# A change to a kernel

A Trainium2 kernel in Tile. Each change is traced through the code before it is run; then its result is given, and at the end why.

## The inputs

From the reference program:

~~~python
D_MODEL = 2048
BATCH = 1
SEQ = 256
DEPTH = 1
CHUNK = 64
D_MIX = D_MODEL
D_ATTN = D_MIX // 2
D_POOL = D_MIX - D_ATTN
HEAD_DIM = 128
N_HEADS = D_ATTN // HEAD_DIM
POOL_WINDOWS = (2, 4, 8, 16)
N_POOL_GROUPS = len(POOL_WINDOWS)
POOL_GROUP_DIM = D_POOL // N_POOL_GROUPS
D_FF = ((8 * D_MODEL // 3 + 127) // 128) * 128
Q_BLOCK = 128
N_MOD = 9
D_IN_PROJ = 3 * D_ATTN + N_HEADS + D_POOL
EPS = 1e-6
kernel_name = "hybrid_fox_pool_macaron_block"
_drawn_inputs = setup_inputs
def setup_inputs(seed: int = 0) -> dict:
    key = jax.random.key(seed)
    ks = jax.random.split(key, 20)
    L = DEPTH
    return {
        "x": _nrm(ks[0], (BATCH, SEQ, D_MODEL), 1.0),
        "c": _nrm(ks[1], (BATCH, D_MODEL), 1.0),
        "w_ada": _nrm(ks[2], (L, D_MODEL, N_MOD * D_MODEL), 0.5 * D_MODEL ** -0.5),
        "b_ada": _nrm(ks[3], (L, N_MOD * D_MODEL), 0.02),
        "ffn1_norm_g": 1.0 + _nrm(ks[4], (L, D_MODEL), 0.05),
        "ffn1_w_in": _nrm(ks[5], (L, D_MODEL, 2 * D_FF), D_MODEL ** -0.5),
        "ffn1_w_out": _nrm(ks[6], (L, D_FF, D_MODEL), D_FF ** -0.5),
        "mix_norm_g": 1.0 + _nrm(ks[7], (L, D_MODEL), 0.05),
        "w_in": _nrm(ks[8], (L, D_MODEL, D_IN_PROJ), D_MODEL ** -0.5),
        "b_forget": jax.random.uniform(ks[9], (L, N_HEADS), jnp.float32, 1.0, 4.0),
        "q_norm_g": 1.0 + _nrm(ks[10], (L, HEAD_DIM), 0.05),
        "k_norm_g": 1.0 + _nrm(ks[11], (L, HEAD_DIM), 0.05),
        "pool_w": _nrm(ks[12], (L, N_POOL_GROUPS, POOL_GROUP_DIM, POOL_GROUP_DIM), POOL_GROUP_DIM ** -0.5),
        "pool_scale": 1.0 + _nrm(ks[13], (L, D_POOL), 0.1),
        "w_out": _nrm(ks[14], (L, D_MIX, D_MODEL), D_MIX ** -0.5),
        "ffn2_norm_g": 1.0 + _nrm(ks[15], (L, D_MODEL), 0.05),
        "ffn2_w_in": _nrm(ks[16], (L, D_MODEL, 2 * D_FF), D_MODEL ** -0.5),
        "ffn2_w_out": _nrm(ks[17], (L, D_FF, D_MODEL), D_FF ** -0.5),
        "final_norm_g": 1.0 + _nrm(ks[18], (D_MODEL,), 0.05),
    }
def setup_inputs(seed=0):
    import zlib
    import numpy as np
    out = dict(_drawn_inputs(seed))
    spreads = {}
    factors = {'b_ada': 2.884,
     'ffn1_norm_g': 7.48,
     'mix_norm_g': 5.109,
     'q_norm_g': 8.0,
     'k_norm_g': 8.0,
     'pool_scale': 2.864,
     'ffn2_norm_g': 7.303}
    for name, (base, spread) in spreads.items():
        noise = np.random.default_rng([zlib.crc32(name.encode()), seed]).standard_normal(out[name].shape)
        drawn = base * np.exp(spread * noise) if base else spread * noise
        out[name] = __import__('jax').numpy.asarray(drawn.astype(out[name].dtype))
    for name, factor in factors.items():
        out[name] = (out[name] * factor).astype(out[name].dtype)
    return out
~~~

## The kernel

This version passes the check below.

~~~python
from contextlib import ExitStack
import numpy as np
import concourse.bass as bass
import concourse.tile as tile
from concourse import mybir
from concourse._compat import with_exitstack
from concourse.masks import make_identity
F32 = mybir.dt.float32
F32R = mybir.dt.float32r
AF = mybir.ActivationFunctionType
ALU = mybir.AluOpType
AX = mybir.AxisListType
P = 128
SEQ = 256
D = 2048
KD = D // P
FF = 5504
KF = FF // P
NH = 8
HD = 128
UT = 8
UN = UT * P
AHEAD, RAW, RADA = 3, 5, 2
SETTLE = 1
LAG = 3
GROUP = 3
RATE1, RATE_OUT1, RATE2 = (0.42, 0.33), (0.36, 0.36), (0.39, 0.2)
RATE_K0, RATE_KQ, RATE_V, RATE_U, RATE_OUT = ((r, r) for r in (0.1, 0.5, 0.25, 0.1, 0.38))
FIRST2 = 8
WINDOWS = (2, 4, 8, 16)
EPS = 1e-6
NEG = -3.0e38
QSCALE = float(HD) ** -0.5
PAD = 16
SH1, SC1, G1, SH2, SC2, G2, SH3, SC3, G3 = range(9)
V_ADA = 0
V_N1, V_N2, V_N3, V_NF = 144, 160, 176, 192
V_PS = 208
V_Q, V_K = 216, 217
V_BF = 218
V_END = 219
@with_exitstack
def block_kernel(ctx, tc, order, xT, cvec, wada, wts, wf, vecs, out):
    nc = tc.nc
    const = ctx.enter_context(tc.tile_pool(name="const", bufs=1))
    big = ctx.enter_context(tc.tile_pool(name="big", bufs=1))
    wpool = ctx.enter_context(tc.tile_pool(name="wpool", bufs=1))
    work = ctx.enter_context(tc.tile_pool(name="work", bufs=2))
    psum = ctx.enter_context(tc.tile_pool(name="psum", bufs=4, space=bass.MemoryType.PSUM))
    def mm_tile():
        return psum.tile([P, 512], F32, tag="mm", name="mm", bufs=4)
    def sm_tile():
        return psum.tile([P, 512], F32, tag="sm", name="sm", bufs=4)
    def pair_tile(shape, dt, name):
        return big.tile(shape, dt, tag="pair", name=name, bufs=44)
    crow1 = wpool.tile([1, D], F32, tag="ada", name="crow1", bufs=RADA)
    nc.sync.dma_start(out=crow1, in_=cvec)
    xs = [const.tile([P, 4, SEQ], F32, name=f"x{i}") for i in range(4)]
    for i in range(4):
        nc.sync.dma_start(out=xs[i], in_=xT[:, 4 * i : 4 * i + 4, :])
    x = [xs[d // 4][:, d % 4, :] for d in range(KD)]
    vec = const.tile([P, V_END], F32, name="vec")
    nc.sync.dma_start(out=vec, in_=vecs)
    ones = const.tile([P, P], F32, name="ones")
    nc.vector.memset(ones, 1.0)
    ident = const.tile([P, P], F32, name="ident")
    make_identity(nc, ident)
    eps_t = const.tile([P, 1], F32, name="eps_t")
    nc.vector.memset(eps_t, EPS)
    mod = [const.tile([P, KD], F32, name=f"mod{s}") for s in range(9)]
    crow = const.tile([P, D], F32, name="crow")
    def ada(section, t):
        r = wpool.tile([P, D], F32, tag="ada", name="ada", bufs=RADA)
        nc.sync.dma_start(out=r, in_=wada[section * KD + t])
        def product():
            nc.vector.scalar_tensor_tensor(
                out=r, in0=r, scalar=1.0, in1=crow, op0=ALU.mult, op1=ALU.mult,
                accum_out=mod[section][:, t : t + 1],
            )
        return product
    def bias_ada(s):
        return vec[:, V_ADA + s * KD : V_ADA + (s + 1) * KD]
    todo = []
    begun = []
    chains = []
    state = {"loaded": 0, "split": 0, "at": UT, "piece": -1, "cur": None, "credit": 0.0, "rate": RATE1}
    ready = []
    def plan_sections(*sections):
        todo.extend((s, t, None) for s in sections for t in range(KD))
    def load_one():
        s, t, then = todo.pop(0)
        begun.append((s, t, state["piece"], ada(s, t), then))
    def end_one():
        _, _, _, product, then = begun.pop(0)
        product()
        if then:
            then()
    def later(*steps):
        chains.append(list(steps))
    def step_chains(most=None):
        if most is None:
            for c in chains:
                c.pop(0)()
            chains[:] = [c for c in chains if c]
        else:
            while len(chains) > most:
                for f in chains.pop(0):
                    f()
    def wanted(p, section, tile_):
        return p[0] == section and (tile_ is None or p[1] == tile_)
    def finish(section, tile_=None):
        while any(wanted(p, section, tile_) for p in todo):
            if len(begun) == RADA:
                end_one()
            load_one()
        while any(wanted(p, section, tile_) for p in begun):
            end_one()
    raws, halves = [], []
    def load_piece():
        if state["loaded"] < wts.shape[0]:
            raw = wpool.tile([P, UN], F32, tag="raw", name="raw", bufs=RAW)
            nc.sync.dma_start(out=raw, in_=wts[state["loaded"]])
            raws.append(raw)
            state["loaded"] += 1
    def split_high():
        if raws:
            wh = wpool.tile([P, UN], F32R, tag="wh", name="wh", bufs=AHEAD + 1)
            nc.scalar.copy(out=wh, in_=raws[0])
            halves.append((raws.pop(0), wh))
    def split_low():
        if halves:
            raw, wh = halves.pop(0)
            wl = wpool.tile([P, UN], F32R, tag="wl", name="wl", bufs=AHEAD)
            nc.vector.tensor_sub(out=wl, in0=raw, in1=wh.bitcast(F32))
            ready.append((wh, wl))
    def next_piece():
        state["piece"] += 1
        if not ready:
            split_low()
        state["cur"] = ready.pop(0)
        state["at"] = 0
        split_high()
        split_low()
        load_piece()
        state["credit"] += state["rate"][0 if todo and todo[0][0] in (SC1, SH1, SC3, SH3) else 1]
        if state["credit"] >= 1.0 and todo and len(begun) < RADA:
            state["credit"] -= 1.0
            load_one()
        state["credit"] = min(state["credit"], 2.0)
        step_chains()
        if begun and state["piece"] - begun[0][2] >= LAG:
            end_one()
    def next_tiles(*tiles):
        n = len(tiles)
        order.extend(tiles)
        if state["at"] == UT:
            next_piece()
        a = state["at"]
        state["at"] += n
        return tuple(w[:, a * P : (a + n) * P] for w in state["cur"])
    def mm3(out_ap, hk, tile_, start, stop, shared=False):
        wh, wl = next_tiles(tile_)
        nc.tensor.matmul(out_ap, lhsT=wh, rhs=hk[:, 0, :], start=start, stop=False, skip_group_check=shared)
        nc.tensor.matmul(out_ap, lhsT=wh, rhs=hk[:, 1, :], start=False, stop=False, skip_group_check=shared)
        nc.tensor.matmul(out_ap, lhsT=wl, rhs=hk[:, 0, :], start=False, stop=stop, skip_group_check=shared)
    def inverse_root(r, v, n, guess, rest):
        def first():
            nc.scalar.activation(guess, v, AF.Abs_reciprocal_sqrt, scale=1.0 / n, bias=eps_t)
        def newton():
            nc.vector.scalar_tensor_tensor(out=rest, in0=v, scalar=n * EPS, in1=guess, op0=ALU.add, op1=ALU.mult)
            nc.vector.scalar_tensor_tensor(out=rest, in0=rest, scalar=-0.5 / n, in1=guess, op0=ALU.mult, op1=ALU.mult)
            nc.vector.scalar_tensor_tensor(out=r, in0=rest, scalar=1.5, in1=guess, op0=ALU.add, op1=ALU.mult)
        return first, newton
    class Stats:
        def __init__(self):
            self.acc = None
            self.parts = None
        def add(self, d):
            t = {}
            def square():
                t["sq"] = work.tile([P, SEQ], F32, tag="act", name="sq", bufs=3)
                nc.scalar.activation(t["sq"], x[d], AF.Square)
            def total():
                if d == KD - 1:
                    self.last = t["sq"]
                elif self.acc is None:
                    self.acc = work.tile([P, SEQ], F32, tag="gf", name="acc", bufs=3)
                    nc.vector.tensor_copy(out=self.acc, in_=t["sq"])
                else:
                    nc.vector.tensor_add(out=self.acc, in0=self.acc, in1=t["sq"])
            later(square, total)
            if d == KD - 1:
                step_chains(0)
        def rms_row(self, meanwhile=None):
            st = sm_tile()
            parts = self.parts or (self.acc, self.last)
            for i, part in enumerate(parts):
                nc.tensor.matmul(st[:, :SEQ], lhsT=ones, rhs=part, start=i == 0, stop=i == len(parts) - 1)
            self.row = work.tile([P, SEQ], F32, tag="rrow", name="rrow", bufs=1)
            guess, rest = (work.tile([P, SEQ], F32, tag="hu", name=n, bufs=3) for n in ("guess", "rest"))
            for step in inverse_root(self.row, st[:, :SEQ], D, guess, rest):
                step()
            if meanwhile:
                meanwhile()
            return self.row
    def make_h(d, rrow, a_col, b_col):
        u = work.tile([P, SEQ], F32, tag="hu", name="hu", bufs=3)
        nc.vector.scalar_tensor_tensor(out=u, in0=x[d], scalar=a_col, in1=rrow, op0=ALU.mult, op1=ALU.mult)
        h = big.tile([P, 2, SEQ], F32R, tag="h", name="h", bufs=16)
        def high():
            nc.scalar.activation(h[:, 0, :], u, AF.Identity, bias=b_col)
        def low():
            nc.vector.scalar_tensor_tensor(
                out=h[:, 1, :], in0=u, scalar=b_col, in1=h[:, 0, :].bitcast(F32), op0=ALU.add, op1=ALU.subtract
            )
        return h, high, low
    scales = {s: const.tile([P, KD], F32, name=f"a{s}") for s in (SC1, SC2, SC3)}
    shifts = {s: const.tile([P, KD], F32, name=f"b{s}") for s in (SC1, SC2, SC3)}
    def scale_shift(s_sc, s_sh, v_norm, c):
        a, b = scales[s_sc][:, c], shifts[s_sc][:, c]
        g = vec[:, v_norm : v_norm + KD][:, c]
        nc.vector.tensor_add(out=a, in0=mod[s_sc][:, c], in1=bias_ada(s_sc)[:, c])
        nc.vector.scalar_tensor_tensor(out=a, in0=a, scalar=1.0, in1=g, op0=ALU.add, op1=ALU.mult)
        nc.vector.tensor_add(out=b, in0=mod[s_sh][:, c], in1=bias_ada(s_sh)[:, c])
    def gate(s, factor):
        g = const.tile([P, KD], F32, name=f"g{s}")
        def column(d):
            finish(s, d)
            c = slice(d, d + 1)
            nc.vector.tensor_scalar(
                out=g[:, c], in0=mod[s][:, c], scalar1=bias_ada(s)[:, c], scalar2=factor, op0=ALU.add, op1=ALU.mult
            )
            return g[:, c]
        return column
    def swiglu(ab, j, g):
        t = {}
        def act():
            t["s"] = work.tile([P, SEQ], F32, tag="act", name="silu", bufs=3)
            nc.scalar.activation(t["s"], ab[:, :SEQ], AF.Silu)
        def product():
            t["g"] = work.tile([P, SEQ], F32, tag="gf", name="gf", bufs=3)
            nc.vector.tensor_mul(out=t["g"], in0=ab[:, SEQ:512], in1=t["s"])
            g[j] = pair_tile([P, 2, SEQ], F32R, f"g{j}")
        def high():
            nc.scalar.copy(out=g[j][:, 0, :], in_=t["g"])
        def low():
            nc.vector.tensor_sub(out=g[j][:, 1, :], in0=t["g"], in1=g[j][:, 0, :].bitcast(F32))
        return act, product, high, low
    def preload_root(after):
        warm = work.tile([P, 1], F32, tag="warm", name="warm")
        nc.scalar.activation(warm, after, AF.Square)
        nc.scalar.activation(warm, warm, AF.Abs_reciprocal_sqrt, bias=1.0)
    def ffn_in(name, h_of, is_ready, group):
        spill, g, finished = {}, [None] * KF, []
        done, visits = [0] * KF, 0
        while min(done) < KD:
            n_ready = max(done)
            while n_ready < KD and is_ready(n_ready):
                n_ready += 1
            j = done.index(min(done))
            if done[j] == n_ready:
                h_of(n_ready)
                n_ready += 1
            if n_ready == KD and visits % 2:
                j = done.index(max(n for n in done if n < KD))
            visits += 1
            n = group if visits == 1 else 1
            pairs, ks = range(j, j + n), range(done[j], n_ready)
            done[j : j + n] = [n_ready] * n
            pts = {j: mm_tile() for j in pairs}
            for k, j, half in (
                [(k, j, half) for k in ks for j in pairs for half in range(2)] if n > 1
                else [(k, j, half) for half in range(2) for k in ks]
            ):
                mm3(
                    pts[j][:, half * SEQ : (half + 1) * SEQ], h_of(k), (name, k, half * KF + j),
                    k == ks[0] and not (n > 1 and half), k == ks[-1], shared=n > 1,
                )
            for j in pairs:
                if ks[0] > 0:
                    nc.vector.tensor_add(out=spill[j], in0=pts[j], in1=spill[j])
                if ks[-1] == KD - 1:
                    step_chains(2)
                    later(*swiglu(pts[j] if ks[0] == 0 else spill[j], j, g))
                    finished.append(j)
                elif ks[0] == 0:
                    spill[j] = pair_tile([P, 512], F32, f"spill{j}")
                    if len(ks) == 1 and j % 5 == 4:
                        nc.vector.tensor_copy(out=spill[j], in_=pts[j])
                    else:
                        nc.scalar.copy(out=spill[j], in_=pts[j])
        step_chains(0)
        preload_root(g[finished[-1]][:, 0, :1].bitcast(F32))
        return g, finished
    def residual_out(name, tiles, numbers, gate_of, after=None, late=None):
        st = Stats()
        pts, gates = {}, {}
        def product(d, ks):
            if d not in pts:
                pts[d], gates[d] = mm_tile(), gate_of(d)
            for i in ks:
                mm3(pts[d][:, :SEQ], tiles[numbers[i]], (name, numbers[i], d), i == 0, i == len(numbers) - 1)
        def end(d):
            nc.vector.scalar_tensor_tensor(
                out=x[d], in0=pts[d][:, :SEQ], scalar=gates[d], in1=x[d], op0=ALU.mult, op1=ALU.add
            )
            st.add(d)
            if after:
                after(d)
        n = len(numbers)
        first = 0
        if late:
            n_late, make = late
            product(0, range(n - n_late))
            make()
            product(1, range(n - n_late))
            for d in range(2):
                product(d, range(n - n_late, n))
                end(d)
            first = 2
        for d in range(first, KD):
            product(d, range(n))
            end(d)
        return st
    def modulated(s_sc, s_sh, v_norm, rrow_of):
        begun_h, rest, whole = {}, {}, {}
        def start(k, wait=True):
            c = slice(k, k + 1)
            begun_h[k], high, low = make_h(k, rrow_of(), scales[s_sc][:, c], shifts[s_sc][:, c])
            if wait:
                rest[k] = [high, low]
                later(lambda: go_on(k, 1), lambda: go_on(k, 0))
            else:
                high()
                rest[k] = [low]
        def go_on(k, left):
            while len(rest[k]) > left:
                rest[k].pop(0)()
            if not rest[k]:
                whole.setdefault(k, state["piece"])
        def modulation(k):
            scale_shift(s_sc, s_sh, v_norm, slice(k, k + 1))
            if rrow_of() is not None:
                start(k)
        def can_start(k):
            return not any(p[:2] in ((s_sc, k), (s_sh, k)) for p in todo + begun)
        def h_of(k):
            finish(s_sc, k)
            finish(s_sh, k)
            for i in range(k, min(k + 3, KD)):
                if i not in begun_h and can_start(i):
                    start(i, False)
                    if i == k:
                        go_on(i, 0)
            for i in (k, k + 1):
                if i in rest:
                    go_on(i, 0)
            return begun_h[k]
        def is_ready(k):
            if k in begun_h:
                return k in whole and state["piece"] - whole[k] >= SETTLE
            return can_start(k)
        for k in range(KD):
            todo.append((s_sc, k, None))
            todo.append((s_sh, k, (lambda k=k: modulation(k))))
        return h_of, is_ready
    by_hand = (mybir.EngineType.DVE, mybir.EngineType.Activation, mybir.EngineType.SP, mybir.EngineType.PE)
    hand = ExitStack()
    hand.enter_context(tc.manual_schedule(engines=set(by_hand)))
    rows = {}
    h1_of, ready1 = modulated(SC1, SH1, V_N1, lambda: rows.get(1))
    plan_sections(G1)
    h2_of, ready2 = modulated(SC2, SH2, V_N2, lambda: rows.get(2))
    plan_sections(G2)
    h3_of, ready3 = modulated(SC3, SH3, V_N3, lambda: rows.get(3))
    plan_sections(G3)
    st = Stats()
    sq4 = [big.tile([P, 2, SEQ], F32, tag="h", name=f"sq{i}", bufs=16) for i in range(8)]
    for i in range(4):
        pt = mm_tile()
        nc.tensor.matmul(pt, lhsT=ones[:1, :], rhs=crow1[:, i * 512 : (i + 1) * 512], start=True, stop=True)
        nc.scalar.activation(crow[:, i * 512 : (i + 1) * 512], pt, AF.Silu)
        for j in range(2):
            nc.scalar.activation(sq4[2 * i + j], xs[i][:, 2 * j : 2 * j + 2, :], AF.Square)
    preload_root(sq4[7][:, 0, :1])
    for i in range(1, 8):
        nc.vector.tensor_add(out=sq4[0], in0=sq4[0], in1=sq4[i])
    st.parts = (sq4[0][:, 0, :], sq4[0][:, 1, :])
    load_one()
    end_one()
    load_one()
    for _ in range(RAW):
        load_piece()
    load_one()
    rows[1] = st.rms_row(end_one)
    h1_of(0)
    load_one()
    step_chains(0)
    for i in range(AHEAD):
        split_high()
        if i:
            split_low()
            load_piece()
    state["credit"] = 1.0
    g, numbers = ffn_in("ffn1_in", h1_of, ready1, 1)
    gate1 = gate(G1, 0.5)
    state["rate"] = RATE_OUT1
    wfc = pair_tile([P, KD, NH], F32, "wfc")
    nc.sync.dma_start(out=wfc, in_=wf)
    st = residual_out("ffn1_out", g, numbers, gate1)
    state["rate"] = RATE_K0
    mask = pair_tile([P, 384], F32, "mask")
    nc.gpsimd.memset(mask, 0.0)
    for o in (0, 256):
        nc.gpsimd.affine_select(
            out=mask[:, o : o + P], in_=mask[:, o : o + P], compare_op=ALU.is_ge, fill=NEG,
            base=0, pattern=[[-1, P]], channel_multiplier=1,
        )
    tri = pair_tile([P, P], F32, "tri")
    nc.gpsimd.memset(tri, 1.0)
    nc.gpsimd.affine_select(
        out=tri, in_=tri, compare_op=ALU.is_ge, fill=0.0, base=0, pattern=[[1, P]], channel_multiplier=-1,
    )
    sels = [pair_tile([NH, 4, P], F32, f"sel{i}") for i in range(2)]
    sel = [sels[h // 4][:, h % 4, :] for h in range(NH)]
    for h in range(NH):
        nc.gpsimd.tensor_copy(out=sel[h], in_=ident[:NH, h : h + 1].to_broadcast([NH, P]))
    inv = pair_tile([P, 4, PAD], F32, "inv")
    nc.gpsimd.memset(inv, 1.0)
    for i, w in enumerate(WINDOWS):
        for t in range(w - 1):
            nc.gpsimd.memset(inv[:, i, t : t + 1], w / (t + 1))
    wf_raw = [pair_tile([P, 4, P], F32, f"wfr{i}") for i in range(4)]
    wf_h = [pair_tile([P, 4, P], F32R, f"wfh{i}") for i in range(4)]
    wf_l = [pair_tile([P, 4, P], F32R, f"wfl{i}") for i in range(4)]
    for i in range(4):
        nc.gpsimd.memset(wf_raw[i], 0.0)
        nc.gpsimd.tensor_copy(out=wf_raw[i][:, :, :NH], in_=wfc[:, 4 * i : 4 * i + 4, :])
    def split_forget(i):
        def high():
            nc.scalar.copy(out=wf_h[i], in_=wf_raw[i])
        def low():
            nc.vector.tensor_sub(out=wf_l[i], in0=wf_raw[i], in1=wf_h[i].bitcast(F32))
        return high, low
    rows[2] = st.rms_row()
    nlf = pair_tile([P, 2, NH], F32, "nlf")
    nlf_row = pair_tile([NH, SEQ], F32, "nlf_row")
    fcol = pair_tile([P, 2, NH], F32, "fcol")
    frow = pair_tile([NH, SEQ], F32, "frow")
    def forget_logits():
        fp = sm_tile()
        for k in range(KD):
            i, j = divmod(k, 4)
            h = h2_of(k)
            nc.tensor.matmul(fp[:, :SEQ], lhsT=wf_h[i][:, j, :], rhs=h[:, 0, :], start=k == 0, stop=False)
            nc.tensor.matmul(fp[:, :SEQ], lhsT=wf_h[i][:, j, :], rhs=h[:, 1, :], start=False, stop=False)
            nc.tensor.matmul(fp[:, :SEQ], lhsT=wf_l[i][:, j, :], rhs=h[:, 0, :], start=False, stop=k == KD - 1)
        b = vec[:NH, V_BF : V_BF + 1]
        zmin = pair_tile([NH, SEQ], F32, "zmin")
        ez = pair_tile([NH, SEQ], F32, "ez")
        def inputs():
            nc.scalar.activation(ez, fp[:NH, :SEQ], AF.Abs, bias=b)
            nc.vector.tensor_scalar(
                out=zmin, in0=fp[:NH, :SEQ], scalar1=b, scalar2=0.0, op0=ALU.add, op1=ALU.min
            )
        def logs():
            nc.scalar.activation(ez, ez, AF.Exp, scale=-1.0)
            nc.scalar.activation(ez, ez, AF.Ln, bias=1.0)
        later(inputs, logs, lambda: nc.vector.tensor_sub(out=nlf_row, in0=ez, in1=zmin))
    def forget_turn():
        tp = sm_tile()
        for tt in range(2):
            nc.tensor.transpose(
                tp[:, tt * NH : (tt + 1) * NH], nlf_row[:, tt * P : (tt + 1) * P], ident[:NH, :NH]
            )
        later(lambda: nc.vector.tensor_copy(out=nlf, in_=tp[:, : 2 * NH].rearrange("p (a b) -> p a b", a=2)))
    def forget_columns():
        fcp = sm_tile()
        nc.tensor.matmul(fcp[:, 0:NH], lhsT=tri, rhs=nlf[:, 0, :], start=True, stop=True)
        nc.tensor.matmul(fcp[:, NH : 2 * NH], lhsT=ones, rhs=nlf[:, 0, :], start=True, stop=False)
        nc.tensor.matmul(fcp[:, NH : 2 * NH], lhsT=tri, rhs=nlf[:, 1, :], start=False, stop=True)
        later(lambda: nc.vector.tensor_copy(out=fcol, in_=fcp[:, : 2 * NH].rearrange("p (a b) -> p a b", a=2)))
    def forget_rows():
        frp = sm_tile()
        for tt in range(2):
            nc.tensor.matmul(
                frp[:NH, tt * P : (tt + 1) * P], lhsT=fcol[:, tt, :], rhs=ident, start=True, stop=True
            )
        later(lambda: nc.vector.tensor_copy(out=frow, in_=frp[:NH, :SEQ]))
    def project(first, between=()):
        pts = [mm_tile() for _ in range(2)]
        between = dict(between)
        for k in range(KD):
            if k in between:
                between[k]()
            h = h2_of(k)
            wh, wl = next_tiles(*(("w_in", k, first + i) for i in range(4)))
            for tt in range(2):
                hh, hl = (h[:, i, tt * P : (tt + 1) * P] for i in range(2))
                nc.tensor.matmul(pts[tt], lhsT=hh, rhs=wh, start=k == 0, stop=False)
                nc.tensor.matmul(pts[tt], lhsT=hl, rhs=wh, start=False, stop=False)
                nc.tensor.matmul(pts[tt], lhsT=hh, rhs=wl, start=False, stop=k == KD - 1)
        return pts
    def norm_heads(pts, name):
        qr = [pair_tile([P, 4, HD], F32, f"qr{name}{tt}") for tt in range(2)]
        ss = work.tile([P, 8], F32, tag="ss", name="ss")
        r, guess, rest = (work.tile([P, 8], F32, tag=n, name=n) for n in ("rs_r", "rs_guess", "rs_rest"))
        def squares(tt):
            nc.scalar.copy(out=qr[tt], in_=pts[tt].rearrange("p (a b) -> p a b", a=4))
            for i in range(4):
                junk = work.tile([P, HD], F32, tag="diag", name="junk")
                nc.scalar.activation(
                    junk, qr[tt][:, i, :], AF.Square, accum_out=ss[:, tt * 4 + i : tt * 4 + i + 1]
                )
        def scale(tt):
            for i in range(4):
                nc.scalar.activation(
                    qr[tt][:, i, :], qr[tt][:, i, :], AF.Copy, scale=r[:, tt * 4 + i : tt * 4 + i + 1]
                )
        later(lambda: squares(0), lambda: squares(1), *inverse_root(r, ss, HD, guess, rest), lambda: scale(0), lambda: scale(1))
        return qr
    def turn_heads(qr, v_col, name):
        halves = [pair_tile([P, 2, SEQ], F32, f"qt{name}{i}") for i in range(2)]
        def half(tt):
            tp = sm_tile()
            for i in range(4):
                nc.tensor.transpose(tp[:, i * P : (i + 1) * P], qr[tt][:, i, :], ident)
            def keep():
                for i in range(2):
                    nc.scalar.activation(
                        halves[i][:, :, tt * P : (tt + 1) * P],
                        tp[:, i * 2 * P : (i + 1) * 2 * P].rearrange("p (a b) -> p a b", a=2),
                        AF.Copy, scale=vec[:, v_col : v_col + 1],
                    )
            return keep
        later(*[half(tt) for tt in range(2)])
        return [halves[i][:, j, :] for i in range(2) for j in range(2)]
    def keep_values(pts, c):
        for tt in range(2):
            v = pair_tile([P, 512], F32, f"v{c}{tt}")
            values.append(v)
            later(lambda v=v, pt=pts[tt]: nc.scalar.copy(out=v, in_=pt))
    mix = [None] * 16
    values, kT, qT = [], [], []
    probs, turned = {}, {}
    parts = (slice(0, P), slice(P, 384))
    def attend1(h):
        fb = sm_tile()
        nc.tensor.matmul(fb[:, :SEQ], lhsT=sel[h], rhs=frow, start=True, stop=True)
        lg = sm_tile()
        nc.tensor.matmul(lg[:, :P], lhsT=qT[h][:, :P], rhs=kT[h][:, :P], start=True, stop=True)
        nc.tensor.matmul(lg[:, P:384], lhsT=qT[h][:, P:], rhs=kT[h], start=True, stop=True)
        lo = pair_tile([P, 384], F32, f"lo{h}")
        mx = work.tile([P, 2], F32, tag="mx", name="mx", bufs=3)
        sums = work.tile([P, 2], F32, tag="sums", name="sums", bufs=3)
        rs = work.tile([P, 2], F32, tag="rs", name="rs", bufs=3)
        def logits():
            nc.vector.scalar_tensor_tensor(
                out=lo[:, :P], in0=fb[:, :P], scalar=fcol[:, 0, h : h + 1], in1=mask[:, :P],
                op0=ALU.subtract, op1=ALU.add,
            )
            nc.vector.scalar_tensor_tensor(
                out=lo[:, P:384], in0=fb[:, :SEQ], scalar=fcol[:, 1, h : h + 1], in1=mask[:, P:384],
                op0=ALU.subtract, op1=ALU.add,
            )
            nc.vector.scalar_tensor_tensor(
                out=lo, in0=lg[:, :384], scalar=QSCALE, in1=lo, op0=ALU.mult, op1=ALU.add
            )
            for tt in range(2):
                nc.vector.reduce_max(out=mx[:, tt : tt + 1], in_=lo[:, parts[tt]], axis=AX.X)
            nc.vector.tensor_scalar_mul(out=mx, in0=mx, scalar1=-1.0)
        def exps():
            for tt in range(2):
                nc.scalar.activation(
                    lo[:, parts[tt]], lo[:, parts[tt]], AF.Exp, bias=mx[:, tt : tt + 1],
                    accum_out=sums[:, tt : tt + 1],
                )
        def scale():
            nc.vector.reciprocal(out=rs, in_=sums)
            for tt in range(2):
                nc.scalar.activation(lo[:, parts[tt]], lo[:, parts[tt]], AF.Copy, scale=rs[:, tt : tt + 1])
        later(logits, exps, scale)
        probs[h] = lo
    def attend2(h):
        tp = sm_tile()
        for i in range(3):
            nc.tensor.transpose(tp[:, i * P : (i + 1) * P], probs[h][:, i * P : (i + 1) * P], ident)
        turned[h] = pair_tile([P, 384], F32, f"pT{h}")
        later(lambda: nc.scalar.copy(out=turned[h], in_=tp[:, :384]))
    def attend3(h):
        c, o = divmod(h, 4)
        hs = slice(o * HD, (o + 1) * HD)
        pT = turned[h]
        av = sm_tile()
        nc.tensor.matmul(av[:, :SEQ], lhsT=values[2 * c][:, hs], rhs=pT[:, :SEQ], start=True, stop=False)
        nc.tensor.matmul(av[:, P:SEQ], lhsT=values[2 * c + 1][:, hs], rhs=pT[:, SEQ:384], start=False, stop=True)
        m = mix[h] = pair_tile([P, 2, SEQ], F32R, f"mix{h}")
        later(
            lambda: nc.scalar.copy(out=m[:, 0, :], in_=av[:, :SEQ]),
            lambda: nc.vector.tensor_sub(out=m[:, 1, :], in0=av[:, :SEQ], in1=m[:, 0, :].bitcast(F32)),
        )
    pooled = {}
    def pool_tile(j):
        pt = mm_tile()
        for k in range(KD):
            mm3(pt[:, :SEQ], h2_of(k), ("w_in", k, 24 + j), k == 0, k == KD - 1)
        gi = j // 2
        u = pair_tile([P, PAD + SEQ], F32, f"u{j}")
        nc.gpsimd.memset(u[:, :PAD], 0.0)
        t = {}
        def means():
            cur, n, w, at = u, PAD + SEQ, 1, 0
            while w < WINDOWS[gi]:
                nxt = pair_tile([P, PAD + SEQ], F32, f"win{j}{w}")
                nc.vector.tensor_add(out=nxt[:, at + w : n], in0=cur[:, at + w : n], in1=cur[:, at : n - w])
                at += w
                cur, w = nxt, 2 * w
            t["pm"] = pair_tile([P, SEQ], F32, f"pm{j}")
            nc.vector.tensor_mul(out=cur[:, PAD : PAD + PAD], in0=cur[:, PAD : PAD + PAD], in1=inv[:, gi, :])
            nc.vector.scalar_tensor_tensor(
                out=t["pm"], in0=cur[:, PAD:], scalar=1.0 / w, in1=u[:, PAD:], op0=ALU.mult, op1=ALU.subtract
            )
            pooled[j] = pair_tile([P, 2, SEQ], F32R, f"pool{j}")
        later(
            lambda: nc.scalar.copy(out=u[:, PAD:], in_=pt[:, :SEQ]),
            means,
            lambda: nc.scalar.copy(out=pooled[j][:, 0, :], in_=t["pm"]),
            lambda: nc.vector.tensor_sub(
                out=pooled[j][:, 1, :], in0=t["pm"], in1=pooled[j][:, 0, :].bitcast(F32)
            ),
        )
    def pool_map(gi):
        for dt in range(2):
            pt = mm_tile()
            for ct in range(2):
                mm3(pt[:, :SEQ], pooled[2 * gi + ct], ("pool", 2 * gi + ct, dt), ct == 0, ct == 1)
            j = 2 * gi + dt
            ps = vec[:, V_PS + j : V_PS + j + 1]
            m = mix[8 + j] = pair_tile([P, 2, SEQ], F32R, f"mix{8 + j}")
            later(
                lambda m=m, pt=pt, ps=ps: nc.scalar.activation(m[:, 0, :], pt[:, :SEQ], AF.Copy, scale=ps),
                lambda m=m, pt=pt, ps=ps: nc.vector.scalar_tensor_tensor(
                    out=m[:, 1, :], in0=pt[:, :SEQ], scalar=ps, in1=m[:, 0, :].bitcast(F32),
                    op0=ALU.mult, op1=ALU.subtract,
                ),
            )
    def do(*calls):
        def run():
            for f, h in calls:
                f(h)
        return run
    k0 = norm_heads(project(8), "k0")
    state["rate"] = RATE_KQ
    later(*[step for i in range(4) for step in split_forget(i)])
    k1 = norm_heads(project(12), "k1")
    kT += turn_heads(k0, V_K, "k0")
    forget_logits()
    q0 = norm_heads(project(0), "q0")
    kT += turn_heads(k1, V_K, "k1")
    forget_turn()
    q1 = norm_heads(project(4), "q1")
    qT += turn_heads(q0, V_Q, "q0")
    forget_columns()
    state["rate"] = RATE_V
    keep_values(project(16, {4: forget_rows, 8: do((attend1, 0)), 12: do((attend1, 1))}), 0)
    qT += turn_heads(q1, V_Q, "q1")
    attend1(2)
    keep_values(project(20, {
        3: do((attend2, 0)), 6: do((attend2, 1), (attend3, 0), (attend1, 3)), 9: do((attend2, 2), (attend3, 1)),
        12: do((attend1, 4), (attend3, 2)), 15: do((attend2, 3)),
    }), 1)
    state["rate"] = RATE_U
    steps = (
        ((attend3, 3), (attend1, 5)), ((attend2, 4),), ((attend3, 4), (attend2, 5), (attend1, 6)), (),
        ((attend3, 5), (attend2, 6), (attend1, 7)), (), ((attend3, 6), (attend2, 7)), ((attend3, 7),),
    )
    for i, j in enumerate((6, 7, 4, 5, 2, 3, 0, 1)):
        pool_tile(j)
        do(*steps[i])()
        if i >= 3 and i % 2:
            pool_map((9 - i) // 2)
    step_chains(0)
    state["rate"] = RATE_OUT
    gate2 = gate(G2, 1.0)
    numbers = (0, 1, 2, 3, 4, 5, 14, 15, 12, 13, 6, 10, 11, 7, 8, 9)
    def last_map():
        pool_map(0)
        step_chains(0)
    st = residual_out("w_out", mix, numbers, gate2, late=(2, last_map))
    for k in range(FIRST2):
        finish(SC3, k)
        finish(SH3, k)
    rows[3] = st.rms_row()
    state["rate"] = RATE2
    g, numbers = ffn_in("ffn2_in", h3_of, ready3, GROUP)
    gate3 = gate(G3, 0.5)
    ys = [big.tile([P, 2, SEQ], F32, tag="h", name=f"y{i}", bufs=16) for i in range(KD // 2)]
    def scaled(d):
        nc.scalar.activation(ys[d // 2][:, d % 2, :], x[d], AF.Copy, scale=vec[:, V_NF + d : V_NF + d + 1])
    st = residual_out("ffn2_out", g, numbers, gate3, after=scaled)
    rrow4 = st.rms_row()
    for i in range(KD // 2):
        nc.vector.tensor_mul(
            out=ys[i], in0=ys[i], in1=rrow4.rearrange("p (a b) -> p a b", a=1).to_broadcast([P, 2, SEQ])
        )
        nc.sync.dma_start(out=out[:, 2 * i : 2 * i + 2, :], in_=ys[i])
    hand.close()
def _tiles(matrices, order):
    tiles = {n: w.reshape(w.shape[0] // P, P, w.shape[1] // P, P) for n, w in matrices.items()}
    out = np.empty((len(order) // UT, P, UT, P), np.float32)
    for i, (n, k, c) in enumerate(order):
        out[i // UT, :, i % UT, :] = tiles[n][k, :, c, :]
    return out.reshape(-1, P, UN)
def _cols(v):
    return np.ascontiguousarray(v.reshape(-1, P).T)
def kernel(**inputs):
    import concourse.bacc as bacc
    from concourse.bass_utils import run_bass_kernel_spmd
    a = {k: np.asarray(v) for k, v in inputs.items()}
    w_in = a["w_in"][0]
    w_qkvu = np.concatenate([w_in[:, :3072], w_in[:, 3080:]], axis=1)
    matrices = {
        "ffn1_in": a["ffn1_w_in"][0], "ffn1_out": a["ffn1_w_out"][0],
        "w_in": w_qkvu, "pool": a["pool_w"][0].reshape(1024, 256), "w_out": a["w_out"][0],
        "ffn2_in": a["ffn2_w_in"][0], "ffn2_out": a["ffn2_w_out"][0],
    }
    n_loads = sum(w.size for w in matrices.values()) // (P * UN)
    wada = np.ascontiguousarray(a["w_ada"][0].T).reshape(144, P, D)
    wf = np.ascontiguousarray(w_in[:, 3072:3080].reshape(KD, P, NH).transpose(1, 0, 2))
    vecs = np.concatenate(
        [
            _cols(a["b_ada"][0]),
            _cols(a["ffn1_norm_g"][0]),
            _cols(a["mix_norm_g"][0]),
            _cols(a["ffn2_norm_g"][0]),
            _cols(a["final_norm_g"]),
            _cols(a["pool_scale"][0]),
            _cols(a["q_norm_g"][0]),
            _cols(a["k_norm_g"][0]),
            np.pad(a["b_forget"][0], (0, P - NH))[:, None],
        ],
        axis=1,
    )
    xT = np.ascontiguousarray(a["x"][0].T.reshape(KD, P, SEQ).transpose(1, 0, 2))
    arrays = {
        "xT": xT, "cvec": a["c"], "wada": wada, "wts": None, "wf": wf,
        "vecs": np.ascontiguousarray(vecs),
    }
    shapes = {n: (n_loads, P, UN) if v is None else v.shape for n, v in arrays.items()}
    nc = bacc.Bacc("TRN2", target_bir_lowering=False, num_devices=1, dynamic_dma_scratch_size=1024)
    args = [nc.dram_tensor(f"in_{n}", shape, F32, kind="ExternalInput").ap() for n, shape in shapes.items()]
    o = nc.dram_tensor("out_0", (P, KD, SEQ), F32, kind="ExternalOutput").ap()
    order = []
    with tile.TileContext(nc, schedule_with_timeline_sim=True) as tc:
        block_kernel(tc, order, *args, o)
    arrays["wts"] = _tiles(matrices, order)
    r = run_bass_kernel_spmd(nc, [{f"in_{n}": v for n, v in arrays.items()}], core_ids=[0])
    got = r.results[0]["out_0"]
    return np.ascontiguousarray(got.transpose(1, 0, 2).reshape(D, SEQ).T)[None]
~~~

## The check

Each version is built for the chip and then run in the instruction-level simulator with its race detector on. The run must end, and the outputs must be finite and agree with the reference within bounds. A version can fail by a data race, a semaphore race, a deadlock, NaN or inf, wrong values, a read of memory that it has not written, or a refusal by the build. The simulator fills memory that was never written with NaN and refuses most reads of bytes that still belong to an earlier tile. Tile gives a tile its slot at its first write; tiles of one tag take their slots in the order in which the code first writes them, while other ready work may be reordered; a deadlock over slots is found when the kernel is built. The race detector takes semaphore waits and drains, with what follows from them, as order. Queue order serves between TensorE's matmuls and transposes, except in the row-tile case below; on another engine it does not order a compute instruction's write after an earlier compute instruction's read, whatever the distance. It also counts as data races, when nothing orders them, two engines on one PSUM bank and 32-partition quadrant, reads included; two matmuls from different row tiles of one tiling mode into one bank and quadrant; and two Pool instructions in which different Q7 cores both read or both write the same 16 partitions, the cores being counted from each operand's start partition. A wait on an engine's compute instruction covers its earlier compute instructions. Most reads of SBUF or PSUM bytes last written under another tensor's name are refused, padding included.

## Change 1, to the kernel above

~~~diff
--- before.py
+++ after.py
@@ -27,6 +27,9 @@
 RATE1, RATE_OUT1, RATE2 = (0.42, 0.33), (0.36, 0.36), (0.39, 0.2)
 RATE_K0, RATE_KQ, RATE_V, RATE_U, RATE_OUT = ((r, r) for r in (0.1, 0.5, 0.25, 0.1, 0.38))
 FIRST2 = 8
+RAW2 = 2
+STATS_AT = 4
+BEGIN2, BEGIN3 = (1, 4, 6, 8, 10, 12, 14), (3, 5, 7)
 WINDOWS = (2, 4, 8, 16)
 EPS = 1e-6
 NEG = -3.0e38
@@ -214,6 +217,27 @@
                 out=h[:, 1, :], in0=u, scalar=b_col, in1=h[:, 0, :].bitcast(F32), op0=ALU.add, op1=ALU.subtract
             )
         return h, high, low
+    def make_raw(d, a_col, b_col):
+        h = big.tile([P, 2, SEQ + 2], F32R, tag="h", name="hraw", bufs=16)
+        b2 = b_col.to_broadcast([P, 2])
+        def high():
+            nc.scalar.activation(h[:, 0, :SEQ], x[d], AF.Copy, scale=a_col)
+            nc.scalar.copy(out=h[:, 0, SEQ:], in_=b2)
+        def low():
+            nc.vector.scalar_tensor_tensor(
+                out=h[:, 1, :SEQ], in0=x[d], scalar=a_col, in1=h[:, 0, :SEQ].bitcast(F32),
+                op0=ALU.mult, op1=ALU.subtract,
+            )
+            nc.vector.tensor_sub(out=h[:, 1, SEQ:], in0=b2, in1=h[:, 0, SEQ:].bitcast(F32))
+        return h, high, low
+    def apply_row(out_, pt, row):
+        b = work.tile([P, 1], F32, tag="rawb", name="rawb", bufs=4)
+        def scale():
+            nc.vector.tensor_mul(out=out_, in0=pt[:, :SEQ], in1=row)
+            nc.vector.tensor_copy(out=b, in_=pt[:, SEQ : SEQ + 1])
+        def shift():
+            nc.scalar.activation(out_, out_, AF.Identity, bias=b)
+        return scale, shift
     scales = {s: const.tile([P, KD], F32, name=f"a{s}") for s in (SC1, SC2, SC3)}
     shifts = {s: const.tile([P, KD], F32, name=f"b{s}") for s in (SC1, SC2, SC3)}
     def scale_shift(s_sc, s_sh, v_norm, c):
@@ -250,9 +274,20 @@
         warm = work.tile([P, 1], F32, tag="warm", name="warm")
         nc.scalar.activation(warm, after, AF.Square)
         nc.scalar.activation(warm, warm, AF.Abs_reciprocal_sqrt, bias=1.0)
-    def ffn_in(name, h_of, is_ready, group):
+    def ffn_in(name, h_of, is_ready, group=1, raw=None):
         spill, g, finished = {}, [None] * KF, []
         done, visits = [0] * KF, 0
+        if raw:
+            raw_of, meanwhile, row = raw
+            for j in range(RAW2):
+                spill[j] = pair_tile([P, 512], F32, f"spill{j}")
+                for half in range(2):
+                    pt = mm_tile()
+                    for k in range(FIRST2):
+                        mm3(pt[:, : SEQ + 2], raw_of(k), (name, k, half * KF + j), k == 0, k == FIRST2 - 1)
+                        meanwhile(j, half, k)
+                    later(*apply_row(spill[j][:, half * SEQ : (half + 1) * SEQ], pt, rows[row]))
+                done[j] = FIRST2
         while min(done) < KD:
             n_ready = max(done)
             while n_ready < KD and is_ready(n_ready):
@@ -322,8 +357,23 @@
             product(d, range(n))
             end(d)
         return st
-    def modulated(s_sc, s_sh, v_norm, rrow_of):
+    def modulated(s_sc, s_sh, v_norm, rrow_of, n_raw=0):
         begun_h, rest, whole = {}, {}, {}
+        raws_, final = {}, set()
+        def begin_raw(k):
+            c = slice(k, k + 1)
+            raws_[k], *steps = make_raw(k, scales[s_sc][:, c], shifts[s_sc][:, c])
+            rest["raw", k] = steps
+            later(lambda: go_on(("raw", k), 1), lambda: go_on(("raw", k), 0))
+        def set_final(k):
+            final.add(k)
+            if k < n_raw and can_start(k):
+                begin_raw(k)
+        def raw_of(k):
+            finish(s_sc, k)
+            finish(s_sh, k)
+            go_on(("raw", k), 0)
+            return raws_[k]
         def start(k, wait=True):
             c = slice(k, k + 1)
             begun_h[k], high, low = make_h(k, rrow_of(), scales[s_sc][:, c], shifts[s_sc][:, c])
@@ -342,6 +392,8 @@
             scale_shift(s_sc, s_sh, v_norm, slice(k, k + 1))
             if rrow_of() is not None:
                 start(k)
+            elif k < n_raw and k in final:
+                begin_raw(k)
         def can_start(k):
             return not any(p[:2] in ((s_sc, k), (s_sh, k)) for p in todo + begun)
         def h_of(k):
@@ -363,16 +415,16 @@
         for k in range(KD):
             todo.append((s_sc, k, None))
             todo.append((s_sh, k, (lambda k=k: modulation(k))))
-        return h_of, is_ready
+        return h_of, is_ready, start, set_final, raw_of
     by_hand = (mybir.EngineType.DVE, mybir.EngineType.Activation, mybir.EngineType.SP, mybir.EngineType.PE)
     hand = ExitStack()
     hand.enter_context(tc.manual_schedule(engines=set(by_hand)))
     rows = {}
-    h1_of, ready1 = modulated(SC1, SH1, V_N1, lambda: rows.get(1))
+    h1_of, ready1, _, _, _ = modulated(SC1, SH1, V_N1, lambda: rows.get(1))
     plan_sections(G1)
-    h2_of, ready2 = modulated(SC2, SH2, V_N2, lambda: rows.get(2))
+    h2_of, _, start2, final2, raw2_of = modulated(SC2, SH2, V_N2, lambda: rows.get(2), KD)
     plan_sections(G2)
-    h3_of, ready3 = modulated(SC3, SH3, V_N3, lambda: rows.get(3))
+    h3_of, ready3, start3, final3, raw3_of = modulated(SC3, SH3, V_N3, lambda: rows.get(3), FIRST2)
     plan_sections(G3)
     st = Stats()
     sq4 = [big.tile([P, 2, SEQ], F32, tag="h", name=f"sq{i}", bufs=16) for i in range(8)]
@@ -402,12 +454,12 @@
             split_low()
             load_piece()
     state["credit"] = 1.0
-    g, numbers = ffn_in("ffn1_in", h1_of, ready1, 1)
+    g, numbers = ffn_in("ffn1_in", h1_of, ready1)
     gate1 = gate(G1, 0.5)
     state["rate"] = RATE_OUT1
     wfc = pair_tile([P, KD, NH], F32, "wfc")
     nc.sync.dma_start(out=wfc, in_=wf)
-    st = residual_out("ffn1_out", g, numbers, gate1)
+    st1 = residual_out("ffn1_out", g, numbers, gate1, after=final2)
     state["rate"] = RATE_K0
     mask = pair_tile([P, 384], F32, "mask")
     nc.gpsimd.memset(mask, 0.0)
@@ -442,7 +494,6 @@
         def low():
             nc.vector.tensor_sub(out=wf_l[i], in0=wf_raw[i], in1=wf_h[i].bitcast(F32))
         return high, low
-    rows[2] = st.rms_row()
     nlf = pair_tile([P, 2, NH], F32, "nlf")
     nlf_row = pair_tile([NH, SEQ], F32, "nlf_row")
     fcol = pair_tile([P, 2, NH], F32, "fcol")
@@ -508,7 +559,7 @@
         def squares(tt):
             nc.scalar.copy(out=qr[tt], in_=pts[tt].rearrange("p (a b) -> p a b", a=4))
             for i in range(4):
-                junk = work.tile([P, HD], F32, tag="diag", name="junk")
+                junk = work.tile([P, HD], F32, tag="junk", name="junk", bufs=1)
                 nc.scalar.activation(
                     junk, qr[tt][:, i, :], AF.Square, accum_out=ss[:, tt * 4 + i : tt * 4 + i + 1]
                 )
@@ -600,10 +651,14 @@
             lambda: nc.vector.tensor_sub(out=m[:, 1, :], in0=av[:, :SEQ], in1=m[:, 0, :].bitcast(F32)),
         )
     pooled = {}
-    def pool_tile(j):
+    def pool_tile(j, raw=None):
         pt = mm_tile()
         for k in range(KD):
-            mm3(pt[:, :SEQ], h2_of(k), ("w_in", k, 24 + j), k == 0, k == KD - 1)
+            if raw:
+                mm3(pt[:, : SEQ + 2], raw2_of(k), ("w_in", k, 24 + j), k == 0, k == KD - 1)
+                raw(k)
+            else:
+                mm3(pt[:, :SEQ], h2_of(k), ("w_in", k, 24 + j), k == 0, k == KD - 1)
         gi = j // 2
         u = pair_tile([P, PAD + SEQ], F32, f"u{j}")
         nc.gpsimd.memset(u[:, :PAD], 0.0)
@@ -621,8 +676,9 @@
                 out=t["pm"], in0=cur[:, PAD:], scalar=1.0 / w, in1=u[:, PAD:], op0=ALU.mult, op1=ALU.subtract
             )
             pooled[j] = pair_tile([P, 2, SEQ], F32R, f"pool{j}")
+        copy = (lambda: nc.scalar.copy(out=u[:, PAD:], in_=pt[:, :SEQ]),)
         later(
-            lambda: nc.scalar.copy(out=u[:, PAD:], in_=pt[:, :SEQ]),
+            *(apply_row(u[:, PAD:], pt, rows[2]) if raw else copy),
             means,
             lambda: nc.scalar.copy(out=pooled[j][:, 0, :], in_=t["pm"]),
             lambda: nc.vector.tensor_sub(
@@ -649,36 +705,45 @@
             for f, h in calls:
                 f(h)
         return run
+    def root2(k):
+        if k == STATS_AT:
+            rows[2] = st1.rms_row()
+    def begin2(k):
+        if k in BEGIN2:
+            start2(BEGIN2.index(k))
+    pool_tile(6, root2)
+    pool_tile(7, begin2)
     k0 = norm_heads(project(8), "k0")
     state["rate"] = RATE_KQ
     later(*[step for i in range(4) for step in split_forget(i)])
     k1 = norm_heads(project(12), "k1")
     kT += turn_heads(k0, V_K, "k0")
     forget_logits()
-    q0 = norm_heads(project(0), "q0")
+    q0 = norm_heads(project(0, {8: forget_turn, 12: forget_columns}), "q0")
     kT += turn_heads(k1, V_K, "k1")
-    forget_turn()
-    q1 = norm_heads(project(4), "q1")
+    q1 = norm_heads(project(4, {4: forget_rows}), "q1")
     qT += turn_heads(q0, V_Q, "q0")
-    forget_columns()
     state["rate"] = RATE_V
-    keep_values(project(16, {4: forget_rows, 8: do((attend1, 0)), 12: do((attend1, 1))}), 0)
+    keep_values(project(16, {
+        3: do((attend1, 0)), 6: do((attend1, 1)), 9: do((attend2, 0)), 12: do((attend1, 2)), 15: do((attend2, 1)),
+    }), 0)
     qT += turn_heads(q1, V_Q, "q1")
-    attend1(2)
     keep_values(project(20, {
-        3: do((attend2, 0)), 6: do((attend2, 1), (attend3, 0), (attend1, 3)), 9: do((attend2, 2), (attend3, 1)),
-        12: do((attend1, 4), (attend3, 2)), 15: do((attend2, 3)),
+        2: do((attend1, 3)), 4: do((attend3, 0), (attend2, 2)), 6: do((attend1, 4)), 8: do((attend3, 1), (attend2, 3)),
+        10: do((attend1, 5)), 12: do((attend3, 2), (attend2, 4)), 15: do((attend1, 6)),
     }), 1)
     state["rate"] = RATE_U
     steps = (
-        ((attend3, 3), (attend1, 5)), ((attend2, 4),), ((attend3, 4), (attend2, 5), (attend1, 6)), (),
-        ((attend3, 5), (attend2, 6), (attend1, 7)), (), ((attend3, 6), (attend2, 7)), ((attend3, 7),),
+        ((attend3, 3), (attend2, 5)), ((attend1, 7), (attend3, 4)), ((attend2, 6), (attend3, 5)),
+        ((attend2, 7), (attend3, 6)), ((attend3, 7),), (),
     )
-    for i, j in enumerate((6, 7, 4, 5, 2, 3, 0, 1)):
+    for i, j in enumerate((4, 5, 2, 3, 0, 1)):
         pool_tile(j)
         do(*steps[i])()
-        if i >= 3 and i % 2:
-            pool_map((9 - i) // 2)
+        if i == 0:
+            pool_map(3)
+        if i in (3, 5):
+            pool_map((7 - i) // 2)
     step_chains(0)
     state["rate"] = RATE_OUT
     gate2 = gate(G2, 1.0)
@@ -686,13 +751,17 @@
     def last_map():
         pool_map(0)
         step_chains(0)
-    st = residual_out("w_out", mix, numbers, gate2, late=(2, last_map))
-    for k in range(FIRST2):
-        finish(SC3, k)
-        finish(SH3, k)
-    rows[3] = st.rms_row()
+    st2 = residual_out(
+        "w_out", mix, numbers, gate2, late=(2, last_map),
+        after=lambda d: final3(d - KD + FIRST2) if d >= KD - FIRST2 else None,
+    )
+    def root3(j, half, k):
+        if (j, half, k) == (0, 0, STATS_AT):
+            rows[3] = st2.rms_row()
+        if j == RAW2 - 1 and half and k in BEGIN3:
+            start3(BEGIN3.index(k))
     state["rate"] = RATE2
-    g, numbers = ffn_in("ffn2_in", h3_of, ready3, GROUP)
+    g, numbers = ffn_in("ffn2_in", h3_of, ready3, GROUP, (raw3_of, root3, 3))
     gate3 = gate(G3, 0.5)
     ys = [big.tile([P, 2, SEQ], F32, tag="h", name=f"y{i}", bufs=16) for i in range(KD // 2)]
     def scaled(d):
~~~

### Trace

1. The diff in order.
 - Constants: `RAW2`, `STATS_AT`, `BEGIN2` (seven entries), `BEGIN3` (three).
 - `make_raw`: tag "h" tiles `[P, 2, 258]`, F32R. `apply_row`: tag "rawb", bufs=4.
 - `ffn_in`: a raw phase on two j, with PSUM tag "mm" and `spill[j]`.
 - `modulated`: `begin_raw`, `set_final`, `raw_of`; `modulation` gets an `elif`; more functions are returned.
 - Unpackings; `residual_out` of ffn1_out gets `after=final2`; `rms_row` for section 2 moves.
 - `junk` gets its own tag with bufs=1.
 - `pool_tile` gets `raw`: 258 PSUM columns, then `apply_row`.
 - `root2`, `begin2`; pool tiles 6 and 7 run first; forget and attention calls are reordered.
 - w_out gets `final3`; `root3` sets `rows[3]` and starts three h tiles.

2. Space. Before, in bytes per partition with 32-byte padding:
 - const: 16384+896+512+512+32+576+8192+384+192 = 27680.
 - pair 44*2048 = 90112; h 16*2048 = 32768; wpool 16384+20480+16384+12288 = 65536.
 - work: 9216+1024+64+64+192+1024+288 = 11872.
 - Sum 227968. Active 229376 less the kernel's 1024-byte scratch is 228352.
 - After: h slots are 2064, padded to 2080, +512; rawb +128; junk drops 512. The sum is 228096, which fits.

3. Raw algebra and operands. Does the row factor commute? `make_raw` splits a*x into high and low and puts b into columns 256 and 257. `pt[:, :256]` times row plus `pt[:, 256]` equals W^T(a*x*row + b). All 258 columns of both halves are written before `mm3` reads them, since `raw_of` runs `go_on(("raw", k), 0)`. 258 fp32 columns fit one bank. ScalarE and VectorE read SBUF and PSUM legally. The algebra holds.

4. Can `raws_[k]` be missing? `modulation(k)` takes the `start` branch once the row exists.
 - ffn1_in is 2*43*16/8 = 172 pieces; at 0.42, then 0.33, it gets through SC1/SH1, G1 and about 18 of the 32 loads of section 2.
 - ffn1_out is 86 pieces at 0.36, about 31 loads, which covers the other 14.
 - So section 2 is finished before `rows[2]`, and each k begins raw in `set_final` or in the `elif`, never both.
 - For section 3 the pieces between give about 31 loads, and only 16 are needed for `FIRST2`. No key is missing.

5. Tag "h" at the change of kind. The 16 raw tiles fill all slots. `start2(0)` comes after the k=1 products of `pool_tile(7, begin2)`, by which time raw tile 0 has had its last `mm3`. At k=14, when `start2(6)` is called, raw tile 6 has been read too; the h tile takes its slot later, at its first write, the queued `high`. These slots free in order.

6. Tag "hu", bufs=3. `make_h` writes `u` on VectorE at once inside `start2`, while `start` with wait=True queues the readers: `later(lambda: go_on(k, 1), lambda: go_on(k, 0))`. `high` reads `u` on the first step and `low` on the second. Are there enough steps between seven starts?
 - Steps come only from `next_piece`, at `state["at"] == UT`. 1376 tiles of ffn1_in and 688 of ffn1_out are both multiples of 8, so `pool_tile(6)` starts on a boundary. Its 16 tiles are two pieces, so `pool_tile(7)` also turns a piece at k=0 and k=8 only.
 - k=1: `start2(0)` writes u0. k=4: u1. k=6: u2. The guess and rest of `rms_row` had their readers in pool tile 6, so three slots could be had; all three are now taken.
 - k=8: `mm3` calls `next_piece`, then `step_chains()`, which pops one step from each chain. h0, h1 and h2 get `high`. Their `low` steps stay queued.
 - Then `begin2(8)` calls `start2(3)`, which writes u3 as the fourth "hu" tile.

7. Could anything emit `low` of h0 before that write? `raw2_of(k)` runs `go_on` with the key `("raw", k)` only. `h_of`, which would drain the plain keys, is not called in raw pool tiles. `end_one` runs an ada product; a section-2 modulation is already past, and `begin_raw` does not touch these chains. `step_chains(0)` is absent here. So nothing drains them.

8. What the machine then meets. u3 needs the slot of u0, u1 or u2. Each of those still has `low`, a VectorE read, as a pending accessor. VectorE is among the `by_hand` engines under `tc.manual_schedule`, so it keeps the written order: the u3 write stands before every one of these `low` instructions. The write waits for a release that depends on an instruction behind it in the same queue. At k=10, 12 and 14 three more writes come in front of them. The next step of the chains is only at the first piece of `project(8)`. The cycle does not depend on timing.

9. The old code had no such run: its `h_of` called `start(i, False)` for at most three i, with `go_on` for k and k+1 draining. The new `BEGIN3` has three starts at k=3, 5, 7 of one half; the guess and rest written at (0,0,4) are consumed by then, so they fit. But a modulation in that interval would add a fourth; the load that decides it need not be settled.

10. Remaining places, briefly.
 - Tag "rrow", bufs=1: `rows[2]` is last read by the h2 starts and the two `apply_row` scales, long before `rows[3]`. It closes.
 - Raw phase of ffn2: each half is one piece, so the `scale` step of a PSUM tile comes at the next half's first `mm3`; four "mm" slots suffice.
 - Attention order: `forget_turn`, `forget_columns` and `forget_rows` are separated by pieces that run their queued copies, and `frow` is queued at k=4 of `project(4)`, before `attend1(0)`.
 - "junk" with bufs=1 has writes from ScalarE alone; Tile supplies the waits.

11. Forecast: space, algebra and "h" slots hold. The certain fault is the slot cycle on "hu", met while the kernel is built and before any value is computed, so it ranks first: the fourth `u` write ahead of the first `low` on the same hand-ordered engine.

Verdict before the run: it deadlocks (chance of passing: 5 in 100).

### Result

The version deadlocked.

~~~text
DeadlockException: Deadlock detected!
Tile hu_9330 (needed by I-9331, InstTensorScalarPtr from kernel.py::211) is waiting for a slot of tag 'hu' (without tag= or offset=, a tile's tag is its name) of pool 'work' (bufs=3); all of that tag's slots are held by hu_9290, hu_9302, hu_9311.
Tile raw_9374 (needed by I-9375, InstDMACopy from kernel.py::125) is waiting for a slot of tag 'raw' (without tag= or offset=, a tile's tag is its name) of pool 'wpool' (bufs=5); all of that tag's slots are held by raw_9087, raw_9198, raw_9240, raw_9276, raw_9321.
If the tiles on a line above must be live at the same time, raise bufs= for their tag or give some of them another tag.
  line 823, in kernel: with tile.TileContext(nc, schedule_with_timeline_sim=True) as tc:
~~~

## Trying a fix

Steps 6 to 8: hu_9330 is the fourth `u`, held off by hu_9290, hu_9302 and hu_9311 of `begin2`, each lacking its `low`. A repair must run chain steps between starts; bufs=4 needs 1024 bytes more, which exceeds what is left. `BEGIN3` has the slip when a modulation precedes.

~~~diff
--- before.py
+++ after.py
@@ -711,4 +711,5 @@
     def begin2(k):
         if k in BEGIN2:
+            step_chains()
             start2(BEGIN2.index(k))
     pool_tile(6, root2)
@@ -760,4 +761,5 @@
             rows[3] = st2.rms_row()
         if j == RAW2 - 1 and half and k in BEGIN3:
+            step_chains()
             start3(BEGIN3.index(k))
     state["rate"] = RATE2
~~~

Each start now follows a step: at k=4 `high` of h0, at k=6 its `low`, so at most three `u` tiles are live. In `root3` a modulated `u` is drained before the third start. Space is unchanged. The waiting raw tile likely only follows from the blocked queue. The risk is a hidden fault in the reordered attention calls or in the "pair" and PSUM slots; recounting the pieces found each producer emitted before its reader. Chance of passing: 80 in 100.

The patched version passed the check.

The build now ends and the outputs agree, though the patched version was not run on a chip. The patch cures the fault: readers are emitted between the starts and the slot count stays. Chain steps are not the only repair, as the try has it: any code that emits the `low` of a holder before the fourth `u` write would break this cycle. It gives up some spacing, because `step_chains` advances every chain, those of `pool_tile(6, root2)` included. The line in `root3` was never run alone, and no run shows that a modulation falls there, so its need is unproven.

## Why change 1 failed

A tile that needs a slot while all of its tag's slots are held waits for the last use, read or write, of one of the holders, and on an engine under `manual_schedule` a reader written later cannot pass the waiting write. The message shows the fourth `hu` tile waiting for three held slots. That the `low` reads of those three tiles are written after it on VectorE comes from the code. Before the change, section 2 was started through `h_of`, whose `go_on` calls kept the waiting reads few.

On a chip. The build stops while the instructions are being ordered, so no program exists and nothing reaches a chip.

The trace in hindsight. The forecast was right. Step 6 decided it, by counting four `u` writes against one chain step; steps 7 and 8 closed the ways out and named the queue order. The space sum of 228096 recounts correctly, and the patched version has the same tiles. The load counts in step 4 are rounded estimates; the pass supports their conclusion. Step 9 left open a fourth `hu` tile from a modulation near the `BEGIN3` starts; no piece turns between k=3 and k=7, so such a modulation could come only at an earlier turn, at k=0 of that half or of the half before, after that turn's chain step. The failing build stopped before that place, and the patched version puts a chain step before each of those starts, so its pass does not tell whether the unpatched lines would have met it. The trace did not foresee the `raw_9374` line; the patched version passes with `RAW` unchanged, which fits a wait that only followed from the blocked queue.

To carry over. When a change starts several tiles of one tag, and their writes and their last readers, queued for later steps, share an engine kept in written order, count the steps emitted between the first write and the write that exceeds bufs, and check that a holder's last reader is among them.
